# A change to a kernel

A Trainium2 kernel in raw Bass. Each change is traced through the code before it is run; then its result is given, and at the end why.

## The inputs

From the reference program:

~~~python
D_MODEL = 1024
BATCH = 1
SEQ = 256
DEPTH = 1
HEAD_DIM = 64
A_HEADS = 8
DIL_PATTERNS = ((128, 1), (512, 4), (2048, 16))
DIL_BLOCK = 128
B_HEADS = 8
B_KV_HEADS = 2
B_GROUP = B_HEADS // B_KV_HEADS
CMP_LEN = 32
CMP_STRIDE = 16
CMP_HIDDEN = 128
SEL_BLOCK = 64
SEL_TOPN = 16
SEL_Q_CHUNK = 64
CMP_OVERLAP = (1.0, 2.0, 2.0, 2.0, 1.0)
WIN_LEN = 512
WIN_BLOCK = 128
N_BRANCH = 3
REL_BUCKETS = 32
REL_MAX_DIST = 2048
N_HEADS_TOTAL = A_HEADS + B_HEADS
FFN_HIDDEN = ((-(-8 * D_MODEL // 3)) + 255) // 256 * 256
RMS_EPS = 1e-6
A_WIDTH = A_HEADS * HEAD_DIM
B_WIDTH = B_HEADS * HEAD_DIM
KV_WIDTH = B_KV_HEADS * HEAD_DIM
GATE_WIDTH = B_HEADS * N_BRANCH
IN_SPLITS = (A_WIDTH, A_WIDTH, A_WIDTH, B_WIDTH, KV_WIDTH, KV_WIDTH, KV_WIDTH, KV_WIDTH, KV_WIDTH, KV_WIDTH, GATE_WIDTH)
IN_WIDTH = sum(IN_SPLITS)
SCALE = HEAD_DIM ** -0.5
DEPTH_2 = 2
GRID_W = 64
CTX_LEN = 256
ATT_HEADS = 8
ATT_HEAD_DIM = 64
ATT_QK_DIM = ATT_HEADS * 2 * ATT_HEAD_DIM
Q_BLOCK = 128
def setup_inputs(seed=0):
    out = dict(first_inputs(seed))
    for name, value in second_inputs(seed + 1).items():
        if name != "x":
            out[name + "_2"] = value
    return out
def setup_inputs(seed=0):
    import zlib
    import numpy as np
    out = dict(_drawn_inputs(seed))
    spreads = {}
    factors = {'norm1_g': 6.628,
     'rel_bias': 3.438,
     'cmp_k_b1': 8.0,
     'cmp_v_b1': 8.0,
     'norm2_g': 3.781,
     'norm_f_g': 2.703,
     'norm_mix_g_2': 3.022,
     'conv_b_2': 8.0,
     'ssd_d_2': 8.0,
     'ssd_norm_g_2': 5.019,
     'lambda_q1_2': 3.237,
     'lambda_k1_2': 8.0,
     'lambda_q2_2': 6.235,
     'lambda_k2_2': 7.09,
     'attn_subln_g_2': 6.591}
    for name, (base, spread) in spreads.items():
        noise = np.random.default_rng([zlib.crc32(name.encode()), seed]).standard_normal(out[name].shape)
        drawn = base * np.exp(spread * noise) if base else spread * noise
        out[name] = jnp.asarray(drawn.astype(out[name].dtype))
    for name, factor in factors.items():
        out[name] = (out[name] * factor).astype(out[name].dtype)
    return out
~~~

## The kernel

This version passes the check below. Parts that the changes do not touch are left out, as marked.

~~~python
import math
from contextlib import ExitStack
import numpy as np
import concourse.bass as bass
from concourse import mybir
S = 256
T = 512
D = 1024
P = 128
KC = D // P
HD = 64
NEG = -1.0e30
# ... lines 13 to 41 left out
for _l in range(2):
    GEMMS |= {f"wout2{_l}": 8, f"f1{_l}": 32, f"f2{_l}": 8}
BARRIERS = {"wout1": 3}
SEGMENTS = {"wout1": 1, "down1": 2, "wout20": 2, "f20": 2, "wout21": 1, "f21": 0}
ALONE = {"down1": 2, "wout20": 2, "f20": 2, "wout21": 2, "f21": 2}
NORMS = {"wout1": 0, "down1": 1, "wout20": 2, "f20": 3, "wout21": 4, "f21": 5}
MID = {("ffn1", 8): (0, 2), ("down1", 2): (0, 4), ("wout20", 0): (0, 8), ("f10", 2): (1, 0), ("f10", 5): (1, 2),
       ("f10", 6): (1, 4), ("wout21", 0): (1, 8)}
def parts_of(pair):
    return [(pair[0], pair[1] + k, j) for k in range(2) for j in range(4)]
BESIDE = {}
for _ph, _steps, _parts in (("ffn1", range(1, 17, 2), parts_of((0, 2))), ("ffn1", (17, 19, 21), parts_of((0, 4))[:3]),
                            ("down1", range(5), parts_of((0, 4))[3:]), ("merge0", range(8), parts_of((0, 8))),
                            ("f10", range(24), parts_of((1, 0)) + parts_of((1, 2)) + parts_of((1, 4))),
                            ("merge1", range(8), parts_of((1, 8)))):
    for _s, _part in zip(_steps, _parts):
        BESIDE[_ph, _s] = _part
SUMMED = sorted(MID.values())
def conditions(pair):
    return 1 if pair[0] == 1 and pair[1] >= 4 else 2
GAP = {"wout1": (0, 0), "down1": (0, 6), "wout20": (0, 10), "f20": (1, 6), "wout21": (1, 10)}
QUICK = []
QUICK += [("fu", 0, 0)] + [(x, n, 0) for n in range(1, FC1 // 2) for x in ("fg", "fu")]
DOWN = len(QUICK)
QUICK += [("down1", n, b) for n in range(4) for b in range(3)]
MERGE, WOUT, F1, F2, END = [], [], [], [], []
for _l in range(2):
    MERGE.append(len(QUICK))
    QUICK += [(f"{x}{_l}", p, b) for p in range(4) for x in ("ga", "gs", "so", "ao") if p or x in ("so", "ao")
              for b in range(1 + (x == "so"))]
    WOUT.append(len(QUICK))
    QUICK += [(f"wout2{_l}", n, 0) for n in range(1, 4)]
    F1.append(len(QUICK))
    QUICK += [(f"f1{_l}", n, 0) for n in range(1, 16)]
    F2.append(len(QUICK))
    QUICK += [(f"f2{_l}", n, b) for n in range(4) for b in range(4)]
    END.append(len(QUICK) - 1)
UNGATED = -1
LAST_BLOCK = {"so0": 1, "so1": 1, "down1": 2, "f20": 3, "f21": 3}
def layer_of(j):
    return int(j >= MERGE[1])
def quick_keys(j):
    ph, n, b = QUICK[j]
    if ph in ("f20", "f21"):
        pair = [(ph, n, 4 * k + b) for k in range(2)]
    elif ph == "down1":
        pair = [(ph, n, 3 * k + b) for k in range(2)]
    elif ph in ("fg", "fu"):
        pair = [("ffn1", n, 2 * k + (ph == "fu")) for k in range(2)]
    elif ph[:2] in ("f1", "wo"):
        pair = [(ph, n // 2, 2 * (n % 2) + k) for k in range(2)]
    else:
        pair = [("merge", layer_of(j), 2 * n + k, ph[:2] + str(b) * (ph[:2] == "so")) for k in range(2)]
    return pair + [(ph + "sums", n, b, k) for k in range(2)]
def quick_first(j):
    return QUICK[j][2] == 0
def quick_last(j):
    return QUICK[j][2] == LAST_BLOCK.get(QUICK[j][0], 0)
def quick_group(j):
    return sum(quick_first(i) for i in range(j + 1)) - 1
GROUPS = quick_group(len(QUICK) - 1) + 1
def quick_banks(g):
    ph, n, _ = next(QUICK[j] for j in range(len(QUICK)) if quick_group(j) == g)
    if ph == "f21":
        return [4, 5, 5, 7]
    if ph[:2] == "wo":
        start = 4 * (n - 1)
    elif ph[:2] in ("fg", "fu"):
        start = 4 * (2 * n + (ph == "fu") - 1) + 2
    elif ph[:2] == "f1":
        start = 4 * (n - 1) + 2
    elif ph in ("down1", "f20"):
        start = 4 * n + 2
    else:
        start = 4 * (g - quick_group(MERGE[int(ph[2])])) + 2
    return [2 + (start + k) % 6 for k in range(4)]
def quick_half(j):
    return S if MERGE[0] <= j < MERGE[1] else P
def quick_depth(j):
    return 3 if QUICK[j][0] == "down1" and QUICK[j][2] == 2 else 4
# ... lines 122 to 128 stand in the diff
    bank = quick_banks(g)[k]
    for earlier in range(g - 1, -1, -1):
        if bank in quick_banks(earlier):
            return 3 * earlier + max(n for b, n in zip(quick_banks(earlier), (1, 1, 2, 3)) if b == bank)
    return 0
def tokens_of(j):
    ph, n, b = QUICK[j]
    of = {"ga0": "xn0", "gs0": "xn0", "ga1": "xn1", "gs1": "xn1", "fu": "fg"}.get(ph, ph)
    return of, n if ph in ("ga0", "gs0", "so0", "ao0") else 0, b
TOKEN_SUMS = []
for _j in range(len(QUICK)):
    if tokens_of(_j) not in [_job[:3] for _job in TOKEN_SUMS]:
        TOKEN_SUMS.append((*tokens_of(_j), _j))
def sums_job(j):
    return [job[:3] for job in TOKEN_SUMS].index(tokens_of(j))
def sums_again(k):
    of, n, b, _ = TOKEN_SUMS[k]
    return any(job[0] == of and job[2] == b for job in TOKEN_SUMS[:k])
def sums_before(k):
    return sum(3 if sums_again(i) else 4 for i in range(k))
FWD = [2, 3, 0, 1]
BWD = [3, 2, 1, 0]
FRONT = ("x0", "x1", "B", "C", "z0", "z1")
def early_z(l, g):
    return l == 0 and g > 0
def front_order(l, g):
    return (0, 1, 4, 2, 3, 5) if early_z(l, g) else range(6)
YORDER = ([2, 3, 0, 1], [0, 1])
JOBS = ["A0", "B0", "A1", "B1", "A2", "B2", "B3", "A3"]
STEPS = [("A0",), ("C",)]
for _j in JOBS[1:]:
    STEPS += [(_j,)] if _j[0] == "A" else [(_j, 1), (_j, 0)]
FIRST = ("A0q", "A0k", "A0v", "pos")
FILL = {0: (("c0", "c1"), ("B01", "par0", "B23", "mlp", "Bk", "hid", "Bv", "cmp")),
        1: (("A1q",), ()), 2: ((), ("A1k",)), 3: (("A1v",), ("h0",)), 4: (("A2q",), ()), 5: (("A2k",), ()), 6: (("A2v",), ("h1",)),
        7: (("h2", "h3"), ("par1",)), 8: (("A3q",), ("h4",)), 9: (("A3k",), ("h5",)), 10: (("A3v",), ("h6",)),
        11: (("h7", "par2"), ("par3", "par4", "par5"))}
EARLY = {12: (8, 4), 13: (4, 6), 14: (4, 0)}
PIECES = list(FIRST) + [x for k in sorted(FILL) for part in FILL[k] for x in part]
LAST_OF = {"A0k": "A0q", "A1k": "A1q", "A2k": "A2q", "A3k": "A3q"}
WIDE = {"A0v": ((0, 1024, P), (P, 2816, 24)), "C": ((0, 2048, S),), "BQ0": ((0, 1536, S),), "BQ1": ((0, 1792, S),),
        "BS": ((0, 2304, S),), "BV": ((0, 2560, S),)}
MIXER = ["A0q", "A0k"] + list(WIDE) + [f"A{_i}{_t}" for _i in (1, 2, 3) for _t in "qkv"]
def state_parts(l):
    parts = []
    for i, ch in enumerate(YORDER[l]):
        for d, order in enumerate((FWD, BWD)):
            if order.index(ch):
                parts.append((i, d, order.index(ch)))
    return parts
def t5_buckets(dist):
    large = 16 + (np.log(np.maximum(dist, 1).astype(np.float32) / np.float32(16))
                  / math.log(2048 / 16) * 16).astype(np.int32)
    return np.where(dist < 16, dist, np.minimum(large, 31))
def constants():
    c = np.zeros((P, C_END), np.float32)
    p = np.arange(P)
    c[:, C_ID:C_ID + P] = np.eye(P)
    c[:, C_UP:C_UP + P] = p[:, None] <= p[None]
    c[:, C_LO:C_LO + P] = p[:, None] >= p[None]
    c[:, C_ONE:C_ONE + P] = 1.0
    inv = np.float32(10000.0) ** (-np.arange(16, dtype=np.float32) / 16)
    t = np.arange(S)
    ang = np.concatenate([(t // 64).astype(np.float32)[:, None] * inv, (t % 64).astype(np.float32)[:, None] * inv], 1)
    c[:, C_COS:C_COS + S] = np.cos(ang).T[p % 32]
    c[:, C_SIN:C_SIN + S] = np.sin(ang).T[p % 32] * np.where(p % 64 < 32, 1.0, -1.0)[:, None]
    for qt in range(2):
        ends = np.arange(15) * 16 + 31
        c[:, C_CMP + 15 * qt:C_CMP + 15 * qt + 15] = np.where(ends[None] <= (p + 128 * qt)[:, None], 0.0, NEG)
    for m in range(4):
        c[m::32, C_SEL + m] = 1.0
    c[:, C_STK:C_STK + 32] = p[:, None] % 32 == np.arange(32)[None]
    dist = np.arange(LINE) - 127
    hot = (t5_buckets(np.maximum(dist, 0))[None] == np.arange(32)[:, None]).astype(np.float32)
    times = (dist <= 128).astype(int) + (dist % 4 == 0) + (dist % 16 == 0)
    dilated = np.where((dist >= 0) & (times > 0), np.log(np.maximum(times, 1)), NEG)
    causal = np.where(dist >= 0, 0.0, NEG)
    lines = np.concatenate([np.tile(dilated, (8, 1)), np.tile(causal, (8, 1))]).astype(np.float32)
    return {"const": c, "onehot": hot, "lines": lines}
def span(at, n):
# ... lines 209 to 211 left out
def weight_tiles(a):
# ... lines 213 to 262 left out
    for l in range(2):
# ... lines 264 to 279 left out
        for j in range(MERGE[l], F1[l]):
# ... lines 281 to 295 left out
        for i in range(8):
            for t in range(4):
                col((f"f1{l}", i, t), m1, (4 * i + t) * P)
                beside(f"f1{l}", 4 * i + t)
                if t % 2 and i + t > 1:
                    tiles += [(key, []) for key in quick_keys(F1[l] + 2 * i + t // 2 - 1)[2:]]
# ... lines 302 to 310 left out
def build(nc, a, out):
# ... lines 312 to 324 left out
    with ctx:
# ... lines 326 to 451 left out
        q_s, q_v, q_t, q_p1, q_p2, q_p7, q_rel = (
            sem(f"quick_{x}") for x in ("weights_summed", "weights_summed_by_vector", "tokens_summed", "first_kept", "second", "seventh", "read"))
# ... lines 454 to 496 left out
        def quarters(k):
# ... lines 498 to 505 left out
            else:
                n = k - sums_job(MERGE[0])
# ... lines 508 to 567 left out
        def _(pool):
# ... lines 569 to 630 left out
            for j in range(MERGE[0]):
                weights(j)
            pool.drain()
            for l in range(2):
# ... lines 635 to 684 left out
                for j in range(MERGE[l], END[l] + 1):
                    weights(j)
                    if j == MERGE[0] + 5:
# ... lines 688 to 697 left out
        def _(act):
# ... lines 699 to 885 left out
            for l in range(2):
# ... lines 887 to 1066 left out
                for j in range(MERGE[l], WOUT[l]):
# ... lines 1068 to 1083 left out
                for n in range(1, 16):
                    j = F1[l] + n - 1
# ... lines 1086 to 1104 left out
        def _(pe):
# ... lines 1106 to 1436 left out
            def quick(j):
# ... lines 1438 to 1455 left out
                if g == quick_group(MERGE[l]):
                    pe.wait_ge(m_sig, 16 * l + 2)
                if g == quick_group(MERGE[l]) + 1:
# ... lines 1459 to 1463 left out
                if j == F1[l] + 1:
# ... lines 1465 to 1477 left out
                if j == F1[l]:
# ... lines 1479 to 1483 left out
                if g == quick_group(MERGE[l]):
# ... lines 1485 to 1490 left out
                if j in (F1[l] - 1, END[l], MERGE[0] - 1):
# ... lines 1492 to 1501 left out
            for j in range(MERGE[0]):
# ... lines 1503 to 1509 left out
            for l in range(2):
# ... lines 1511 to 1797 left out
                for j in range(MERGE[l], WOUT[l]):
# ... lines 1799 to 1811 left out
                for j in range(WOUT[l], F1[l]):
# ... lines 1813 to 1825 left out
                for j in range(F1[l], END[l] + 1):
# ... lines 1827 to 1838 left out
        def _(dve):
# ... lines 1840 to 2161 left out
            def weights_summed(j):
                if not by_vector(j):
                    return
                wa, wb, w1, w2 = quick_weights(dve, j)
                K = quick_depth(j)
                V.tensor_tensor(w1[:, 0:K, :], wb[:, 0:K, :], wb[:, K:2 * K, :], ALU.add)
                dve.drain()
                V.tensor_tensor(wb[:, 0:K, :], wa[:, 0:K, :], wb[:, 0:K, :], ALU.subtract)
                V.tensor_tensor(w1[:, 4:4 + K, :], w1[:, 0:K, :], wa[:, 0:K, :], ALU.subtract)
                dve.drain()
                V.tensor_tensor(w2[:, 0:K, :], wa[:, K:2 * K, :], w1[:, 4:4 + K, :], ALU.subtract).then_inc(q_v, 1)
            residual("wout1", 2, 4, S, None)
            normed("wout1", S, lambda c, m: prm("norm2_g", k=c))
            weights_summed(0)
# ... lines 2176 to 2183 left out
            for j in range(DOWN):
                ph, i, _ = QUICK[j]
                weights_summed(j + 1)
# ... lines 2187 to 2200 left out
            for j in range(DOWN, MERGE[0]):
                ph, n, b = QUICK[j]
                if j + 1 < MERGE[0]:
                    weights_summed(j + 1)
# ... lines 2205 to 2214 left out
            for l in range(2):
# ... lines 2216 to 2346 left out
                    dve.drain()
                    carried(g, 1)
                    if more:
                        masked(g, 1)
                        conv(g + 1, 1)
                    dve.drain()
                    carried(g, 2)
                    if l == 0:
                        masked(g, 2)
                        masked(g, 3)
                    elif not more:
                        masked(g, 1)
                    if more:
                        conv(g + 1, 2)
                        conv(g + 1, 3)
                    if not more:
                        rope(0)
                    R("skip", 2 * g + 2)
                    R("gated", 2 * g + 2)
                    for t in range(2):
                        R("ychunk", n_ch * (g + 1))
                        y = yz[:, 2 * g + t, 0:nt]
                        V.tensor_tensor(y, y, PS[2 + t][:, 0:nt], ALU.add)
                    dve.drain()
                    for t in range(2):
                        y = yz[:, 2 * g + t, 0:nt]
                        V.tensor_tensor(y, y, zs[:, g % 2, t, 0:nt], ALU.mult).then_inc(ssd["y1"], 1)
                dve.wait_ge(cs_out, 16 * (l + 1))
                name = f"att{l}"
                nq = nt // P
                us = units[name]
                job0 = sums_job(MERGE[l])
                first_token_sums = tokens_summed(job0)
                def out_of(s):
                    h, qt = us[s][0:2]
                    dve.wait_ge(u_pv["att"], 32 * l + s + 1)
                    V.tensor_scalar(otm[:, qt, h, :], PS[7][:, qt * P:(qt + 1) * P], cola[:, s % 4, 4:5], None, ALU.mult)\
                        .then_inc(u_out["att"], 1)
                for s, (h, qt, k0, nk) in enumerate(us):
                    c = cola[:, s % 4, :]
                    dve.wait_ge(u_sc["att"], 32 * l + s + 1)
                    V.tensor_reduce(c[:, 0:2], PSA[:, 2 * (s % 2):2 * (s % 2) + 2, 0:nk], AX.X, ALU.max, negate=True)\
                        .then_inc(u_mx["att"], 1)
                    if h < 7 and qt == nq - 1 and l == 0:
                        rope(h + 1)
                    dve.wait_ge(u_ex["att"], 64 * l + 2 * s + 2)
                    V.reciprocal(c[:, 4:6], c[:, 2:4])
                    dve.drain()
                    V.scalar_tensor_tensor(out=c[:, 6:7], in0=c[:, 2:3], scalar=c[:, 5:6], in1=small[:, 20 + l:21 + l],
                                           op0=ALU.mult, op1=ALU.mult)
                    dve.drain()
                    V.scalar_tensor_tensor(out=Pa[:, s % 2, 0, 0:nk], in0=Pa[:, s % 2, 1, 0:nk], scalar=c[:, 6:7],
                                           in1=Pa[:, s % 2, 0, 0:nk], op0=ALU.mult, op1=ALU.add).then_inc(u_pn["att"], 1)
                    if s == 0:
                        dve.wait_ge(ssd_sum, l + 1)
                        V.tensor_scalar(ssq[:, 0:nt], PS[6][:, 0:nt], 1.0 / DI, EPS, ALU.mult, ALU.add).then_inc(ssd_ms, 1)
                    if h < 7 and qt == nq - 1 and l == 1:
                        rope(h + 1)
                    if s:
                        out_of(s - 1)
                    if (10 if l else 20) <= s < (14 if l else 24):
                        next(first_token_sums, None)
                out_of(len(us) - 1)
                dve.wait_ge(o_sq, 32 * l + len(us))
                V.tensor_scalar(oss[:, 0:nq, :], oss[:, 0:nq, :], 1.0 / P, EPS, ALU.mult, ALU.add).then_inc(o_ms, 1)
                dve.wait_ge(o_rt, l + 1)
                V.reciprocal(oss[:, 0:nq, :], oss[:, 0:nq, :])
                dve.drain()
                for qt in range(nq):
                    V.tensor_tensor(otm[:, qt, :, :], otm[:, qt, :, :], oss[:, qt, :].unsqueeze(2).to_broadcast([P, 8, P]),
                                    ALU.mult).then_inc(o_nm, 1)
                for qt in range(nq):
                    for half in range(2):
                        dve.wait_ge(o_tr, 8 * l + 2 * qt + half + 1)
                        V.tensor_scalar(attT[:, 4 * half:4 * half + 4, qt * P:(qt + 1) * P],
                                        PS[2 * (qt % 2) + half][:, :].rearrange("p (h q) -> p h q", h=4),
                                        small[:, 24 + l:25 + l], None, ALU.mult).then_inc(o_kept, 1)
                dve.wait_ge(ssd_rt, l + 1)
                V.reciprocal(ssq[:, 0:nt], ssq[:, 0:nt])
                dve.drain()
                for k in (1, 2):
                    all_summed(job0 + k)
                sums(f"merge{l}", 0)
                for j in range(MERGE[l], WOUT[l]):
                    weights_summed(j + 1)
                    ph, p, b = QUICK[j]
                    pair = flat((mT, mT1)[l][:, 2 * p:2 * p + 2, :])
                    if ph[:2] == "so" and b == 0 and p:
                        sums(f"merge{l}", 2 * p)
                    if ph[:2] == "ao":
                        sums(f"merge{l}", 2 * p + 1)
                    k = sums_job(j) + 1
                    if k >= job0 + 3 and TOKEN_SUMS[k][3] == j + 1 < WOUT[l]:
                        used(TOKEN_SUMS[k - 1][3] - 1)
                        all_summed(k)
                    if quick_last(j):
                        combined(j)
                    if ph[:2] == "so" and b == 1:
                        gate = kept7[1][:, 0:2 * nt]
                        dve.wait_ge(m_sig, 16 * l + 4 * p + 4)
                        V.tensor_tensor(gate.rearrange("p (a n) -> p a n", a=2), gate.rearrange("p (a n) -> p a n", a=2),
                                        ssq[:, 0:nt].unsqueeze(1).to_broadcast([P, 2, nt]), ALU.mult)
                        dve.drain()
                        V.tensor_tensor(pair, pair, gate, ALU.mult)
                    if ph[:2] == "ao":
                        dve.drain()
                        V.tensor_tensor(kept_at(j), kept_at(j), kept7[0][:, 0:2 * nt], ALU.mult)
                        dve.drain()
                        V.tensor_tensor(pair, pair, kept_at(j), ALU.add).then_inc(m_free, 2)
                k = sums_job(WOUT[l])
                dve.drain()
                last_sums_of_wout = tokens_summed(k)
                for _ in range(3):
                    next(last_sums_of_wout)
                wout = f"wout2{l}"
                if l == 0:
                    dve.wait_ge(h_ready, 1)
                for t in range(2):
                    made(dve, (wout, 0, t))
                    if t:
                        for _ in last_sums_of_wout:
                            pass
                    for m, lo, hi in segments(nt):
                        last = gained(t, m, PS[6 + t][:, lo:hi], 16, S, l)
                    last.then_inc(g_free, 1)
                for j in range(WOUT[l], F1[l]):
                    n = QUICK[j][1]
                    if j + 1 < F1[l]:
                        weights_summed(j + 1)
                    summed(wout, 2 * n - 2, nt)
                    summed(wout, 2 * n - 1, nt)
                    if n == 2:
                        adds(*MID[wout, 0])
                    combined(j, 16)
                normed(wout, nt, lambda c, m: acol[:, 1, c, m:m + 1])
                f1, f2, first1, first2, final = f"f1{l}", f"f2{l}", F1[l], F2[l], END[l]
                dve.wait_ge(n_sh, 8 * NORMS[f"wout2{l}"])
                k = sums_job(first1)
                sums_of_tokens = tokens_summed(k)
                for _ in range(3):
                    next(sums_of_tokens)
                sums(f1, 0)
                made(dve, (f1, 0, 1))
                for _ in sums_of_tokens:
                    pass
                adds(*GAP[f"wout2{l}"])
                sums(f1, 1)
                weights_summed(first1)
                k = sums_job(first2)
                for j in range(first1, final + 1):
                    ph, n, b = QUICK[j]
                    if j < final:
                        weights_summed(j + 1)
                    if ph == f1:
                        sums(f1, 2 * n)
                        sums(f1, 2 * n + 1)
                        if n % 2 == 0:
                            between(f1, n // 2 - 1)
                    if ph == f1 and n in (13, 15):
                        dve.wait_ge(g_free, 4 + g_before[f1] + 4 * (n - 11))
                        all_summed(k + (n - 13) // 2)
                    if ph == f2 and n == 0 and b < 2:
                        used(first2 - 1)
                        dve.wait_ge(g_free, 4 + g_before[f1] + 8 * (b + 3))
                        all_summed(k + 2 + b)
                    if ph == f2 and n and b == 0:
                        summed(f2, 2 * n - 2, nt)
                        summed(f2, 2 * n - 1, nt)
                    if quick_last(j):
                        combined(j, 40 if ph == f2 else None)
                        if ph == "f21":
                            dve.drain()
                            for c in (2 * n, 2 * n + 1):
                                V.tensor_scalar(xnT[:, c, S:T], hT[:, c, 0:S], prm("final", k=c), None, ALU.mult)\
                                    .then_inc(n_hg, 1)
                if l == 0:
                    normed(f2, T, lambda c, m: acol[:, 0, c, m:m + 1])
            dve.wait_ge(n_rt, roots("f21"))
# ... lines 2525 to 2549 left out
~~~

## The check

Each version is built for the chip and then run in the instruction-level simulator with its race detector on. The run must end, and the outputs must be finite and agree with the reference within bounds. A version can fail by a data race, a semaphore race, a deadlock, NaN or inf, wrong values, a read of memory that it has not written, or a refusal by the build. The simulator fills memory that was never written with NaN and refuses most reads of bytes that still belong to an earlier tile.

## Change 1, to the kernel above

~~~diff
--- before.py
+++ after.py
@@ -122,7 +122,7 @@
 def third_at(j):
     return 2 * P if QUICK[j][0] == "f21" else 0
 def by_vector(j):
-    return False
+    return (j < MERGE[0] or MERGE[1] <= j < F1[1]) and j % 2 == 1
 def weights_made(j):
     return sum(by_vector(i) == by_vector(j) for i in range(j + 1))
 def quick_released(g, k):
~~~

### Trace

1. The single hunk makes `by_vector(j)` true for odd j below `MERGE[0]` and for odd j in `MERGE[1] <= j < F1[1]`. It moves those weight sums from `weights(j)` on the pool queue to `weights_summed(j)` on Vector, and splits the count in `weights_made` between the two engines. It touches the weight tiles wa, wb, w1, w2 and the semaphores `q_s` and `q_v`. No shape, bank or tag changes.

2. Indices. `FFN_HIDDEN` is (2731+255)//256*256 = 2816, or 22 chunks of 128, which agrees with the ffn1 steps of `BESIDE` ending at 21; FC1 itself is in left-out lines. Then QUICK holds 1 + 2*10 = 21 entries, so `DOWN` = 21. down1 adds 12, so `MERGE[0]` = 33. A merge adds 2+1 for p=0 and 5 for each of p=1..3, or 18: `WOUT[0]` = 51. Then `F1[0]` = 54, `F2[0]` = 69, `END[0]` = 84, `MERGE[1]` = 85, `WOUT[1]` = 103, `F1[1]` = 106. Vector thus owns 1,3,..,31 (16 jobs) and 85,87,..,105 (11 jobs).

3. Is the arithmetic inside `weights_summed` safe? w1 = wb0+wb1, then `dve.drain()`; wb is overwritten by wa-wb0 only after that read. `w1[:, 4:4 + K, :]` is made before the second drain, and w2 reads it after. The increment sits on the last producing instruction. All operands are 3-D SBUF slices, legal on Vector. K is 3 only for block 2 of down1; the upper half then starts at 4, clear of 0:3. This closes on the two drains.

4. Coverage in the first range. `weights_summed(0)` returns at once. `for j in range(DOWN)` calls j+1 = 1..21. The next loop calls 22..32 under `if j + 1 < MERGE[0]`. Every odd j up to 31 is covered once, so `q_v` should reach 16. Job 1 takes value 1 and job 31 takes 16.

5. Layer 0 after that. The merge loop calls 34..51, the WOUT loop 52..53, then `weights_summed(first1)` is 54, and the last loop calls up to 84 under `if j < final`. All return at once, so `q_v` stays 16.

6. Who sums job 85? The layer 0 loop stops at 84 by `if j < final`. In layer 1 the code from the attention through `sums(f"merge{l}", 0)` has no such call, and the merge loop opens with `weights_summed(j + 1)`, whose first argument is 86. The later calls give 87..103, 104..105 and 106, and the last loop goes on from 107. No printed line calls `weights_summed(85)`. Lines 2216 to 2346 are left out, but they belong to the scan before the attention; the printed place where a first sum would stand has none.

7. Consequence. `weights_made(85)` is 17, `weights_made(87)` is 18, `weights_made(89)` is 19. PE's exact wait lines are left out; `q_v` and `weights_made` exist to supply them. At j=85 Vector's call for 86 returns. At j=86 its call for 87 raises `q_v` to 17, the value that belongs to job 85. PE can then run 85 on sums nobody made, and pass 86, which is even. Job 87 needs 18.

8. Can 18 arrive? The next increment is `weights_summed(89)`, called at j=88. Before it, at j=87, QUICK is `("ao1", 0, 0)`, so `quick_last` is true and `combined(87)` runs, followed by products on `kept_at(j)`. That must await PE's product for job 87, while PE awaits `q_v` >= 18. Vector sits in iteration 87 and PE before job 87: a cycle. Even apart from it, the total is 16+10 = 26 increments, while job 105 needs 27.

9. Remaining places. `weights_summed(103)` precedes `combined(102)`, so it needs wout tiles resident ahead of wout's first product; the ring depth is in left-out lines. Pool's skip inside `weights` is also left out; were pool still to sum those jobs, the tiles would be written twice, but the count in `weights_made` speaks for a split.

10. Weighing. The certain printed gap is job 85, whose parity makes it Vector's and which no printed call serves. Stale operands for job 85 may be read first, but those slots held earlier finite tiles, so the run should go on until the shortfall of `q_v` stops it at job 87. The forecast is a hang; the main reservation is an unseen call in the left-out scan.

Verdict before the run: it deadlocks (chance of passing: 17 in 100).

### Result

The version deadlocked.

~~~text
DeadlockException: Deadlock detected!
simulate(): machine quiescent with 8 timeline(s) still parked — deadlock:
  Core 0: DVE waits for PE, PE waits for DVE.
  Core 0: DVE is stuck at I-20709 (TensorTensor, kernel.py:2167): slot_used1 (Sem113) is 51 and must be >= 52. PE I-14389 (Matmult, kernel.py:1449) would add 1, but comes 4 instructions after I-14385, where PE is stuck; 18 more instructions would add to it.
  Core 0: PE is stuck at I-14385 (EventSemaphore, just before kernel.py:1449): quick_weights_summed_by_vector (Sem238) is 16 and must be >= 17. DVE I-20714 (TensorTensor, kernel.py:2172) would add 1, but comes 5 instructions after I-20709, where DVE is stuck; 9 more instructions would add to it.
  Core 0: SP is stuck at I-1129 (EventSemaphore, just before kernel.py:559): slot_used1 (Sem113) is 51 and must be >= 52. PE I-14389 (Matmult, kernel.py:1449) would add 1, but comes 4 instructions after I-14385, where PE is stuck; 18 more instructions would add to it.
  Core 0: PL is stuck at I-2761 (EventSemaphore, just before kernel.py:625): slot_full3 (Sem103) is 464 and must be >= 480. SP I-1132 (DMACopy, kernel.py:559) would add 16, but comes 2 instructions after I-1129, where SP is stuck; 5 more instructions would add to it.
  Core 0: ACT is stuck at I-5930 (Activation, kernel.py:701): quick_second (Sem241) is 86 and must be >= 87. PE I-14419 (Matmult, kernel.py:1449) would add 1, but comes 30 instructions after I-14385, where PE is stuck; 50 m
~~~

## Trying a fix

Step 6 found it: no printed call serves job 85. PE needs `quick_weights_summed_by_vector` >= 17, that job's count, and it is 16. DVE is already in job 87's first sum (line 2167), wanting `slot_used1` >= 52 from PE's next products. The message is cut at ACT.

~~~diff
--- before.py
+++ after.py
@@ -2428,4 +2428,5 @@
                     all_summed(job0 + k)
                 sums(f"merge{l}", 0)
+                weights_summed(MERGE[l])
                 for j in range(MERGE[l], WOUT[l]):
                     weights_summed(j + 1)
~~~

The added call sums job 85 before Vector turns to 87, so `q_v` reaches 17 in order and ends at 27. In layer 0 it names job 33, which `by_vector` leaves to pool, so it returns. The new risk is a wait for slots: Vector now needs the tiles of 85 before the loop, and those of 103 before `combined(102)`. Both likely fit, since PE's earlier products need nothing later from Vector, but the ring lies in left-out lines. Chance of passing: 82 in 100.

The patched version passed the check.

The patched version passed, so the missing sum was the only fault that this check met, and the slots sufficed for the calls for 85 and 103, which the forecast could only call likely from left-out lines. It was not run on a chip. It cures the fault: job 85 now gets its sums on Vector. Nothing of the change is given up, and the other printed ranges already have their first call.

## Why change 1 failed

The rule is that each job which `by_vector` gives to Vector needs exactly one call of `weights_summed`, made in job order, since PE waits for a count, and before Vector needs a product that lies behind it on PE. The range of the change starts at the odd `MERGE[1]`, where a loop that prepares `j + 1` leaves its own first job out. Before change 1 `by_vector` was always False, so no such call was needed. The waits are in the program, so a chip would hang as well.

The trace in hindsight. The forecast was right, and step 6 decided it: "No printed line calls `weights_summed(85)`". Its doubt about the left-out scan is settled by the message, which leaves only 10 increments.

Step 7 is false in "At j=86 its call for 87 raises `q_v` to 17": that call blocks at its first add, and `q_v` stays 16. So PE does not "run 85 on sums nobody made". Step 8 is false in "Vector sits in iteration 87 and PE before job 87": Vector is in iteration 86, waiting for `slot_used1` and not in `combined(87)`, while PE is at job 85, waiting for 17 and not 18. Step 8's "The next increment is `weights_summed(89)`" is false too: the next was the one for 87, which never came. Step 10's "Stale operands for job 85 may be read first" and "stops it at job 87" fall likewise. The totals 26 and 27 hold.

Step 9 rested on left-out lines. A slot wait did close the cycle, but at job 87, on a slot that PE had still to free. Its doubt about 103 is settled too: the patched version keeps `weights_summed(103)` ahead of `combined(102)` and passes.

To carry over. When a change hands some jobs of a sequence to an engine that prepares job j+1 inside loop j, list the jobs actually called at each loop's start and end against the count the consumer waits for. Check also whether the preparing call can wait for a slot that the consumer frees only after an earlier job.
